# A change to a kernel

A Trainium2 kernel in Tile. Each change is traced through the code before it is run; then its result is given, and at the end why.

## The inputs

From the reference program:

~~~python
D_MODEL = 1024
BATCH = 1
SEQ = 512
DEPTH = 2
DEC_BATCH = 1
DEC_SEQ = 256
PAST_LEN = 128
HEAD_DIM = 64
A_WIDTH = D_MODEL // 2
A_HEADS = A_WIDTH // HEAD_DIM
B_WIDTH = D_MODEL - A_WIDTH
IN_AB = 3 * A_WIDTH + 3 * B_WIDTH
DILATED_BRANCHES = ((128, 1), (512, 4), (2048, 16))
CONV_WIDTH = 3
ROPE_THETA = 500000.0
ROPE_DIM = HEAD_DIM // 4
RWKV_HEAD = 64
RWKV_HEADS = D_MODEL // RWKV_HEAD
DECAY_LORA = 64
AAA_LORA = 64
GATE_LORA = 128
GN_EPS = 64e-5
N_MEM = 256
CA_HEADS = 4
CA_HEAD_DIM = D_MODEL // CA_HEADS
FF_RAW = -(-8 * D_MODEL // 3)
D_FF = -(-FF_RAW // 256) * 256
N_EVEN = (DEPTH + 1) // 2
N_ODD = DEPTH // 2
RMS_EPS = 1e-6
NEG_INF = -1e30
kernel_name = 'hybrid_dilated_conv_rwkv7_encoder'
~~~

The reference program's inputs, by name, type and shape:

~~~text
x_prompt: float32 [1, 512, 1024]
x_sample: float32 [1, 256, 1024]
mem_prompt: float32 [1, 256, 1024]
mem_sample: float32 [1, 256, 1024]
norm_mix: float32 [2, 1024]
norm_cross: float32 [2, 1024]
norm_mem: float32 [2, 1024]
norm_ffn: float32 [2, 1024]
norm_final: float32 [1024]
ab_w_in: float32 [1, 1024, 3072]
ab_w_out: float32 [1, 1024, 1024]
ab_conv: float32 [1, 3, 512]
rw_mu: float32 [1, 6, 1024]
rw_wr: float32 [1, 1024, 1024]
rw_wk: float32 [1, 1024, 1024]
rw_wv: float32 [1, 1024, 1024]
rw_wo: float32 [1, 1024, 1024]
rw_w0: float32 [1, 2, 1024]
rw_w1: float32 [1, 2, 1024, 64]
rw_w2: float32 [1, 2, 64, 1024]
rw_a0: float32 [1, 2, 1024]
rw_a1: float32 [1, 2, 1024, 64]
rw_a2: float32 [1, 2, 64, 1024]
rw_g1: float32 [1, 1024, 128]
rw_g2: float32 [1, 128, 1024]
rw_kk: float32 [1, 1024]
rw_ka: float32 [1, 1024]
rw_rk: float32 [1, 16, 64]
rw_lnx_w: float32 [1, 1024]
rw_lnx_b: float32 [1, 1024]
ca_wq: float32 [2, 1024, 1024]
ca_wkv: float32 [2, 1024, 2048]
ca_wo: float32 [2, 1024, 1024]
ffn_wgu: float32 [2, 1024, 5632]
ffn_wdown: float32 [2, 2816, 1024]
~~~

## The kernel

This version passes the check below. Parts that the changes do not touch are left out, as marked.

~~~python
from contextlib import ExitStack, contextmanager
import concourse.bass as bass
import concourse.tile as tile
from concourse import mybir
from concourse.masks import make_identity
F32 = mybir.dt.float32
F32R = mybir.dt.float32r
I32 = mybir.dt.int32
AF = mybir.ActivationFunctionType
OP = mybir.AluOpType
AX = mybir.AxisListType
PSUM = bass.MemoryType.PSUM
D = 1024
KT = 8
SP, SS = 512, 256
T = SP + SS
SEQS = ((0, SP), (SP, T))
NMEM = 256
DFF = 2816
RMS_EPS = 1e-6
class Net:
    def __init__(self, ctx, tc, a, xs=None):
        self.ctx, self.tc, self.nc, self.a = ctx, tc, tc.nc, a
# ... lines 24 to 47 stand in the diff
    def consts(self):
        nc, a = self.nc, self.a
        self.ident = self.cst.tile([128, 128], F32, name="ident")
        make_identity(nc, self.ident)
        self.ones = self.cst.tile([128, 128], F32, name="ones")
        nc.vector.memset(self.ones, 1.0)
        rows, self.col = [], {}
        for n in ("norm_mix", "norm_cross", "norm_mem", "norm_ffn", "norm_final", "rw_mu", "rw_w0", "rw_a0",
                  "rw_kk", "rw_ka", "rw_rk", "rw_lnx_w", "rw_lnx_b", "ab_conv"):
# ... lines 57 to 63 left out
            self.col[n] = len(rows)
            rows += [(n, r)] + [None] * (r - 1)
        n_rows = len(rows)
        self.par = self.cst.tile([128, n_rows], F32, name="par")
        for t0 in range(0, n_rows, 128):
            n = min(128, n_rows - t0)
            stage = self.tp.tile([128, 128], F32, name="pstage", bufs=1)
            for i, rr in enumerate(rows):
                if rr is None:
# ... lines 73 to 78 left out
                flat = bass.AP(tensor=f.tensor, offset=f.offset + (lo - i) * 128, ap=[[128, hi - lo], [1, 128]])
                nc.sync.dma_start(stage[lo - t0:hi - t0, :], flat)
            ps = self.psm.tile([128, 128], F32, name="sm")
            nc.tensor.transpose(ps[:, :n], stage[:n, :], self.ident[:n, :n])
            nc.vector.tensor_copy(self.par[:, t0:t0 + n], ps[:, :n])
    def p(self, name, i, m):
        c = self.col[name] + i * 8 + m
        return self.par[:, c:c + 1]
    def load_x(self, srcs):
        nc = self.nc
        for src, (s0, s1) in zip(srcs, SEQS):
            for t0 in range(s0, s1, 128):
                st = self.ph.tile([128, D], F32, name="xstage", bufs=3)
                nc.sync.dma_start(st, src[t0 - s0:t0 - s0 + 128, :])
                for h in range(2):
                    ps = self.psm.tile([128, 4, 128], F32, name="sm")
                    for i in range(4):
                        nc.tensor.transpose(ps[:, i, :], st[:, (4 * h + i) * 128:(4 * h + i + 1) * 128], self.ident)
                    for i in range(4):
                        nc.any.tensor_copy(self.x[4 * h + i][:, t0:t0 + 128], ps[:, i, :])
    def rsqrt(self, v, n, eps, scale):
        nc = self.nc
        w = self.tp.tile([128, 16], F32, name="rs_w")
        nc.vector.tensor_scalar(w[:, :n], v, scale, eps, op0=OP.mult, op1=OP.add)
        return self.rsqrt_of(w, n)
    def rsqrt_of(self, w, n):
        nc = self.nc
        y = self.tp.tile([128, 16], F32, name="rs_y")
        t = self.tp.tile([128, 16], F32, name="rs_t")
        b = self.tp.tile([128, 16], I32, name="rs_b")
        nc.vector.tensor_single_scalar(b[:, :n], w[:, :n].bitcast(I32), 1, op=OP.arith_shift_right)
        nc.vector.tensor_scalar(y[:, :n].bitcast(I32), b[:, :n], -1.0, float(0x5f3759df), op0=OP.mult, op1=OP.add)
        for _ in range(4):
            nc.vector.tensor_mul(t[:, :n], y[:, :n], y[:, :n])
            nc.vector.scalar_tensor_tensor(t[:, :n], t[:, :n], -0.5, w[:, :n], op0=OP.mult, op1=OP.mult)
            nc.vector.scalar_tensor_tensor(y[:, :n], t[:, :n], 1.5, y[:, :n], op0=OP.add, op1=OP.mult)
# ... lines 115 to 121 stand in the diff
            nc.tensor.transpose(ps[:, t * 128:(t + 1) * 128], bc[:, t, :], self.ident)
        r = self.nrm.tile([128, T], F32, name="rstd", bufs=2)
        nc.scalar.copy(r[:, :n * 128], ps[:, :n * 128])
        return r
    def rstd(self, acc, n=6):
        nc = self.nc
        ps = self.psm.tile([128, 8], F32, name="sm")
# ... lines 129 to 132 left out
    def split(self, src, g=None, n=T, tag="xs", bufs=16):
        nc = self.nc
        pool = self.xsp if tag == "xs" else self.ph
        hi = pool.tile([128, T], F32R, name=tag, bufs=bufs)
        lo = pool.tile([128, T], F32R, name=tag, bufs=bufs)
        if g is None:
            nc.scalar.copy(hi[:, :n], src)
            nc.vector.tensor_sub(lo[:, :n], src, hi[:, :n].bitcast(F32))
        else:
            nc.scalar.activation(hi[:, :n], src, AF.Copy, scale=g)
            nc.vector.scalar_tensor_tensor(lo[:, :n], src, g, hi[:, :n].bitcast(F32), op0=OP.mult, op1=OP.subtract)
        return hi[:, :n], lo[:, :n]
    def norm_in(self, name, l):
        nc = self.nc
# ... lines 147 to 153 stand in the diff
            else:
                nc.scalar.activation(sq, self.x[m], AF.Square)
                nc.vector.tensor_add(acc, acc, sq)
        return out, self.rstd(acc)
    def wcols(self, w, r0, nk, c0, n):
        nc = self.nc
# ... lines 160 to 166 left out
    def wsplit(self, raw, nk, g, cw):
        nc = self.nc
        for j in range(0, g, cw):
# ... lines 170 to 172 left out
            nc.scalar.copy(hi[:, :, :m], raw[:, :, j:j + m])
# ... lines 174 to 176 left out
    def mm(self, ps, w, xs, start=True, stop=True, seqs=SEQS):
        nc = self.nc
        hi, lo = w
        n = len(xs)
        for k in range(n):
            xh, xl = xs[k]
            wh, wl = hi[:, k, :], lo[:, k, :]
            for s0, s1 in seqs:
                nc.tensor.matmul(ps[:, s0:s1], lhsT=wh, rhs=xh[:, s0:s1], start=start and k == 0, stop=False)
                nc.tensor.matmul(ps[:, s0:s1], lhsT=wh, rhs=xl[:, s0:s1], start=False, stop=False)
                nc.tensor.matmul(ps[:, s0:s1], lhsT=wl, rhs=xh[:, s0:s1], start=False, stop=stop and k == n - 1)
    def ffn(self, l):
        nc = self.nc
        xs, rstd = self.norm_in("norm_ffn", l)
        gu, dn = self.a["ffn_wgu"][l], self.a["ffn_wdown"][l]
        for h0, h1 in ((0, 8), (8, 16), (16, 22)):
            hid = []
            for j in range(h0, h1, 2):
                wg = self.wcols(gu, 0, 8, j * 128, 256)
                wu = self.wcols(gu, 0, 8, DFF + j * 128, 256)
# ... lines 197 to 209 stand in the diff
                    hid.append(self.split(u, tag="hid", bufs=16))
            for m, w in enumerate(self.wcols(dn, h0 * 128, h1 - h0, 0, D)):
                ps = self.pmm.tile([128, T], F32, name="mm")
                self.mm(ps, w, hid)
                nc.vector.tensor_add(self.x[m], self.x[m], ps)
    def mem_kv(self, l):
        nc, a = self.nc, self.a
        ss = self.tp.tile([128, 4], F32, name="mss")
        st = []
        for t in range(4):
            st.append(self.mst.tile([128, D], F32, name="mst", bufs=4))
            nc.sync.dma_start(st[t], a[("mem_prompt", "mem_sample")[t // 2]][(t % 2) * 128:(t % 2) * 128 + 128, :])
            sq = self.mst.tile([128, D], F32, name="msq", bufs=1)
            nc.scalar.activation(sq, st[t], AF.Square, accum_out=ss[:, t:t + 1])
# ... lines 224 to 227 left out
        for m in range(KT):
            ps = self.psm.tile([128, 512], F32, name="sm")
            for t in range(4):
                nc.tensor.transpose(ps[:, t * 128:(t + 1) * 128], st[t][:, m * 128:(m + 1) * 128], self.ident)
            ms.append(self.split(ps, self.p("norm_mem", l, m), 512))
        K = self.kv.tile([128, KT, 512], F32, name="K")
        V = self.kv.tile([128, 4, D], F32, name="V")
        for m, w in enumerate(self.wcols(a["ca_wkv"][l], 0, 8, 0, 2 * D)):
            ps = self.pmm.tile([128, T], F32, name="mm")
            self.mm(ps, w, ms, seqs=((0, 512),))
            if m < KT:
# ... lines 239 to 245 stand in the diff
                nc.tensor.transpose(p2[:, t, :], v[:, t * 128:(t + 1) * 128], self.ident)
            nc.vector.tensor_copy(V[:, :, m * 128:(m + 1) * 128], p2)
        return K, V
    def ca(self, l, kv):
        nc, a = self.nc, self.a
        K, V = kv
        xs, rstd = self.norm_in("norm_cross", l)
        wq = self.wcols(a["ca_wq"][l], 0, 8, 0, D)
        for h in range(4):
            q = []
            for i in range(2):
                ps = self.pmm.tile([128, T], F32, name="mm")
                self.mm(ps, next(wq), xs)
                q.append(self.ph.tile([128, T], F32, name="q", bufs=3))
                nc.vector.tensor_mul(q[i], ps, rstd)
            pT = self.ph.tile([128, 2, T], F32, name="pT", bufs=1)
            for t2 in range(3):
                s = t2 // 2
                ps = self.psm.tile([128, 2, NMEM], F32, name="sm")
# ... lines 265 to 269 left out
                mx = self.tp.tile([128, 2], F32, name="mx")
                nc.vector.reduce_max(mx, ps, axis=AX.X, negate=True)
                nc.vector.tensor_scalar_mul(mx, mx, 1.0 / 16)
                p = self.ph.tile([128, 2, NMEM], F32, name="p", bufs=2)
                den = self.tp.tile([128, 2], F32, name="den")
                for i in range(2):
                    nc.scalar.activation(p[:, i], ps[:, i], AF.Exp, bias=mx[:, i:i + 1], scale=1.0 / 16,
# ... lines 277 to 280 left out
                p2 = self.psm.tile([128, 2, 2, 128], F32, name="sm")
                for i in range(2):
                    for f in range(2):
                        nc.tensor.transpose(p2[:, f, i, :], p[:, i, f * 128:(f + 1) * 128], self.ident)
                nc.scalar.copy(pT[:, :, t2 * 256:(t2 + 1) * 256], p2.rearrange("p f i t -> p f (i t)"))
            o = []
            for c in range(2):
                ps = self.pmm.tile([128, T], F32, name="mm")
                for s, (s0, s1) in enumerate(SEQS):
# ... lines 290 to 292 left out
                o.append(self.split(ps, tag="o", bufs=4))
            for m, w in enumerate(self.wcols(a["ca_wo"][l], h * 256, 2, 0, D)):
                ps = self.pmm.tile([128, T], F32, name="mm")
                self.mm(ps, w, o)
                nc.vector.tensor_add(self.x[m], self.x[m], ps)
    def mixer0_tables(self, pool):
# ... lines 299 to 307 left out
        ph = self.ph
# ... lines 309 to 315 left out
        for i, (win, dil) in enumerate(((128, 1), (512, 4), (2048, 16))):
# ... lines 317 to 328 left out
        nc.vector.tensor_scalar(self.mask, self.cnt, 0.0, -1e30, op0=OP.is_equal, op1=OP.mult)
    def mixer0(self):
        nc, a = self.nc, self.a
        w_in, w_out = a["ab_w_in"][0], a["ab_w_out"][0]
        rot, cnt, mask = self.rot, self.cnt, self.mask
        shuf = list(range(8, 16)) + list(range(8)) + list(range(16, 32))
        xs, rstd = self.norm_in("norm_mix", 0)
# ... lines 336 to 346 stand in the diff
            nc.vector.tensor_add(z, z, r)
            return z
        for p in range(4):
            k = rotary(proj(512 + p * 128, tag="qk", bufs=4))
            q = rotary(proj(p * 128, 0.125, tag="qk", bufs=4))
            v = proj(1024 + p * 128)
            V = self.ph.tile([128, 6, 128], F32, name="V0", bufs=2)
            for h in range(2):
                ps = self.psm.tile([128, 3, 128], F32, name="sm")
                for i in range(3):
                    nc.tensor.transpose(ps[:, i, :], v[:, (3 * h + i) * 128:(3 * h + i + 1) * 128], self.ident)
                nc.scalar.copy(V[:, 3 * h:3 * h + 3, :], ps)
            py = self.pmm.tile([128, T], F32, name="mm")
            for h in range(2):
                hs = slice(64 * h, 64 * h + 64)
                pts = [self.ph.tile([128, 4, 512], F32, name="pT0", bufs=1), self.ph.tile([128, 2, 256], F32, name="pT1", bufs=1)]
                for s, (s0, s1) in enumerate(SEQS):
                    n = s1 - s0
                    pT = pts[s]
                    for t in range(n // 128):
                        off = 384 - 128 * t
                        ps = self.psm.tile([128, 512], F32, name="sm")
                        nc.tensor.matmul(ps[:, :n], lhsT=q[hs, s0 + t * 128:s0 + t * 128 + 128], rhs=k[hs, s0:s1],
                                         start=True, stop=True)
                        e = self.ph.tile([128, 512], F32, name="e", bufs=3)
                        mx = self.tp.tile([128, 1], F32, name="mx0")
                        nc.vector.tensor_tensor_reduce(e[:, :n], ps[:, :n], mask[:, off:off + n], -1.0, 3e38,
                                                       OP.add, OP.min, mx)
                        nc.scalar.activation(e[:, :n], e[:, :n], AF.Exp, bias=mx, scale=-1.0)
                        den = self.tp.tile([128, 1], F32, name="den0")
                        nc.vector.tensor_tensor_reduce(e[:, :n], e[:, :n], cnt[:, off:off + n], 1.0, 0.0,
                                                       OP.mult, OP.add, den)
                        nc.vector.reciprocal(den, den)
                        nc.vector.tensor_scalar_mul(e[:, :n], e[:, :n], den)
                        p2 = self.psm.tile([128, 4, 128], F32, name="sm")
                        for i in range(n // 128):
                            nc.tensor.transpose(p2[:, i, :], e[:, i * 128:(i + 1) * 128], self.ident)
                        nc.scalar.copy(pT[:, :, t * 128:(t + 1) * 128], p2[:, :n // 128])
                    for i in range(n // 128):
                        nc.tensor.matmul(py[hs, s0:s1], lhsT=V[:, s0 // 128 + i, hs], rhs=pT[:, i, :],
                                         start=i == 0, stop=i == n // 128 - 1)
            ya = self.split(py, tag="y", bufs=8)
            cg = proj(2048 + p * 128)
            h = proj(2560 + p * 128)
            U = self.ph.tile([128, T + 4], F32, name="U")
            yb = proj(1536 + p * 128)
            for i, (s0, s1) in enumerate(SEQS):
                o = 1 + 2 * i
                nc.gpsimd.memset(U[:, s0 + o - 1:s0 + o], 0.0)
                nc.gpsimd.memset(U[:, s1 + o:s1 + o + 1], 0.0)
                nc.vector.tensor_mul(U[:, s0 + o:s1 + o], cg[:, s0:s1], h[:, s0:s1])
                nc.vector.tensor_scalar_mul(h[:, s0:s1], U[:, s0 + o:s1 + o], self.cw(1, p))
                nc.vector.scalar_tensor_tensor(h[:, s0:s1], U[:, s0 + o - 1:s1 + o - 1], self.cw(0, p), h[:, s0:s1],
                                               op0=OP.mult, op1=OP.add)
                nc.vector.scalar_tensor_tensor(h[:, s0:s1], U[:, s0 + o + 1:s1 + o + 1], self.cw(2, p), h[:, s0:s1],
                                               op0=OP.mult, op1=OP.add)
            nc.vector.tensor_mul(h, h, yb)
            ybs = self.split(h, tag="y", bufs=8)
            wa = self.wcols(w_out, p * 128, 1, 0, D)
            wb = self.wcols(w_out, 512 + p * 128, 1, 0, D)
            for m in range(KT):
                ps = self.pmm.tile([128, T], F32, name="mm")
# ... lines 409 to 414 left out
    def mixer1_tables(self, c):
# ... lines 416 to 418 left out
        self.tri = c.tile([128, 2, 128], F32, name="tri")
        for d in range(2):
            for r in range(2):
                for q in range(2):
                    strict = q == d
                    nc.vector.tensor_scalar(self.tri[64 * r:64 * r + 64, d, 64 * q:64 * q + 64],
# ... lines 425 to 438 left out
        self.ka = c.tile([128, 2, 8], F32, name="ka2")
        nc.vector.tensor_scalar(self.ka[:, 0, :], self.par[:, k0:k0 + 8], 0.5, None, op0=OP.mult)
        nc.vector.tensor_scalar(self.ka[:, 1, :], self.par[:, k0:k0 + 8], -0.5, 1.0, op0=OP.mult, op1=OP.add)
        self.half = c.tile([128, 4, 8], F32, name="half")
        for i, nm in enumerate(("rw_w0", "rw_a0")):
            k0 = self.col[nm]
            nc.vector.tensor_scalar(self.half[:, 2 * i:2 * i + 2, :].rearrange("p a b -> p (a b)"),
                                    self.par[:, k0:k0 + 16], 0.5, None, op0=OP.mult)
    def mixer1_proj(self, dram, lora):
        nc, a = self.nc, self.a
# ... lines 449 to 455 stand in the diff
                acc = self.nrm.tile([128, T], F32, name="acc", bufs=1)
                nc.scalar.activation(acc, self.x[m], AF.Square)
            else:
                nc.scalar.activation(sq, self.x[m], AF.Square)
                nc.vector.tensor_add(acc, acc, sq)
        rstd = self.rstd(acc)
        xn = []
        for m in range(KT):
            z = self.ph.tile([128, T + 4], F32, name=f"xn{m}")
            xn.append(z)
            for i, (s0, s1) in enumerate(SEQS):
# ... lines 467 to 469 left out
                n = z[:, s0 + o:s1 + o]
                nc.vector.scalar_tensor_tensor(n, self.x[m][:, s0:s1], self.p("norm_mix", 1, m), rstd[:, s0:s1],
                                               op0=OP.mult, op1=OP.mult)
                xx = self.x[m][:, s0:s1]
                nc.gpsimd.tensor_add(xx, z[:, s0 + o - 1:s1 + o - 1], z[:, s0 + o + 1:s1 + o + 1])
                nc.vector.scalar_tensor_tensor(xx, xx, 0.5, n, op0=OP.mult, op1=OP.subtract)
# ... lines 476 to 482 stand in the diff
                                                   xn[m][:, s0 + o:s1 + o], op0=OP.mult, op1=OP.add)
                out.append(self.split(t))
            return out
        def first(w, i):
            raw = self.wp.tile([128, KT, 128], F32, name="wraw", bufs=2)
            if len(w.shape) == 3:
# ... lines 489 to 492 left out
            ps = self.pmm.tile([128, T], F32, name="mm")
            self.mm(ps, next(self.wsplit(raw, KT, 128, 128)), mixed(i))
            return ps
        L = [lora.tile([128, T], F32, name=f"l{n}") for n in "wag"]
        nc.scalar.activation(L[2], first(a["rw_g1"][0], 5), AF.Tanh, scale=0.5)
        nc.vector.tensor_scalar(L[2], L[2], 0.5, 0.5, op0=OP.mult, op1=OP.add)
        nc.scalar.activation(L[0], first(a["rw_w1"][0], 1), AF.Tanh)
        nc.scalar.copy(L[1], first(a["rw_a1"][0], 4))
        rkv = {}
        for n, i, w in (("v", 3, "rw_wv"), ("k", 2, "rw_wk"), ("r", 0, "rw_wr")):
            xs = mixed(i)
# ... lines 504 to 510 stand in the diff
        return xsave, L, rkv
    def head_rsqrt(self, sq, eps, scale, clamp=None):
        nc = self.nc
        ps = self.psm.tile([128, 6, 2], F32, name="sm")
        for t in range(6):
            nc.tensor.matmul(ps[:, t, :], lhsT=sq[:, t * 128:(t + 1) * 128], rhs=self.blk[:, 0:128:64],
                             start=True, stop=True)
        w = self.tp.tile([128, 16], F32, name="rs_w")
        f = ps.rearrange("p t h -> p (t h)")
        if clamp is None:
            nc.vector.tensor_scalar(w[:, :12], f, scale, eps, op0=OP.mult, op1=OP.add)
# ... lines 522 to 547 stand in the diff
            cs = slice(128 * p, 128 * p + 128)
            for i, n in enumerate(("rw_w2", "rw_a2")):
# ... lines 550 to 569 stand in the diff
                        nc.tensor.matmul(ps[:, s0:s1], lhsT=w2[rows, i, :], rhs=L[i][rows, s0:s1], start=True, stop=True)
                    th = t6("th")
                    nc.scalar.activation(th[:, ::-1] if d else th, ps, AF.Tanh, scale=0.5, bias=self.half[:, 2 * i + d, p:p + 1])
                    return th
                rv = (lambda t: t[:, ::-1]) if d else (lambda t: t)
                sg = second(0)
# ... lines 576 to 600 stand in the diff
                BK.append(bk)
            nc.gpsimd.tensor_mul(ks, ks, r)
            rk = self.tp.tile([128, 128], F32, name="rk")
            nc.vector.tensor_scalar_mul(rk, self.blk, self.p("rw_rk", 0, p))
# ... lines 605 to 634 stand in the diff
            tmp = ph.tile([128, 256], F32, name="lt2", bufs=1)
# ... lines 636 to 676 stand in the diff
            for q, i in order:
                s = i + 8 * q
                cd = steps[s]
# ... lines 680 to 689 stand in the diff
                P = C[:, 0:256].rearrange("p (d v) -> p d v", d=2)
                U = C[:, 256:384]
# ... lines 692 to 738 stand in the diff
            y = t6("y")
            nc.scalar.copy(y, ps)
            ps = self.pmm.tile([128, T], F32, name="mm")
            for s0, s1 in SEQS:
                nc.tensor.matmul(ps[:, s0:s1], lhsT=self.blk, rhs=y[:, s0:s1], start=True, stop=True)
            nc.vector.scalar_tensor_tensor(y, ps, -1.0 / 64, y, op0=OP.mult, op1=OP.add)
            sq = t6("ysq")
# ... lines 746 to 760 stand in the diff
            ps = self.pmm.tile([128, T], F32, name="mm")
            self.mm(ps, w, z)
            nc.vector.tensor_add(self.x[m], self.x[m], ps)
# ... lines 764 to 780 stand in the diff
        for m in range(KT):
# ... lines 782 to 788 stand in the diff
        for m in range(KT):
            nc.vector.scalar_tensor_tensor(self.x[m], self.x[m], self.p("norm_final", 0, m), rstd, op0=OP.mult, op1=OP.mult)
    def store_x(self, outs):
        nc = self.nc
        for out, (s0, s1) in zip(outs, SEQS):
            for t0 in range(s0, s1, 128):
                st = self.ph.tile([128, D], F32, name="xstage", bufs=3)
                for h in range(2):
                    ps = self.psm.tile([128, 4, 128], F32, name="sm")
                    for i in range(4):
                        nc.tensor.transpose(ps[:, i, :], self.x[4 * h + i][:, t0:t0 + 128], self.ident)
                    nc.any.tensor_copy(st[:, h * 512:(h + 1) * 512], ps)
                nc.sync.dma_start(out[t0 - s0:t0 - s0 + 128, :], st)
def go(n, xs, ys, subs, final=False):
    with n.dense(), n.phase():
        n.load_x(xs)
    for l, sub in subs:
        if sub == "mix" and l == 0:
            with n.dense(), n.tc.tile_pool(name="m0c", bufs=1) as m0c:
# ... lines 808 to 813 left out
        elif sub == "ca":
            with n.dense(), n.tc.tile_pool(name="kv", bufs=1) as n.kv:
                with n.tc.tile_pool(name="mst", bufs=1) as n.mst:
                    kv = n.mem_kv(l)
                with n.phase():
                    n.ca(l, kv)
        elif sub == "ffn":
            with n.dense(), n.phase():
                n.ffn(l)
    with n.dense(), n.phase():
# ... lines 824 to 829 stand in the diff
    ang = inv[:, None] * np.arange(SP, dtype=np.float32)[None, :]
    rot = np.zeros((2, 128, SP), np.float32)
    rot[0] = 1.0
    for h in (0, 64):
        rot[0, h:h + 8] = rot[0, h + 8:h + 16] = np.cos(ang)
        rot[1, h:h + 8] = -np.sin(ang)
# ... lines 836 to 838 left out
def kernel(**inputs):
# ... lines 840 to 849 left out
    ys = [nc.dram_tensor(f"out_{i}_dram", (1, n, D), F32, kind="ExternalOutput").ap() for i, n in enumerate((SP, SS))]
# ... lines 851 to 854 left out
~~~

## The check

Each version is built for the chip and then run in the instruction-level simulator with its race detector on. The run must end, and the outputs must be finite and agree with the reference within bounds. A version can fail by a data race, a semaphore race, a deadlock, NaN or inf, wrong values, a read of memory that it has not written, or a refusal by the build. The simulator fills memory that was never written with NaN and refuses most reads of bytes that still belong to an earlier tile. Tile gives a tile its slot at its first write; tiles of one tag take their slots in the order in which the code first writes them, while other ready work may be reordered; a deadlock over slots is found when the kernel is built. The race detector takes semaphore waits and drains, with what follows from them, as order. Queue order serves between TensorE's matmuls and transposes, except in the row-tile case below; on another engine it does not order a compute instruction's write after an earlier compute instruction's read, whatever the distance. It also counts as data races, when nothing orders them, two engines on one PSUM bank and 32-partition quadrant, reads included; two matmuls from different row tiles of one tiling mode into one bank and quadrant; and two Pool instructions in which different Q7 cores both read or both write the same 16 partitions, the cores being counted from each operand's start partition. A wait on an engine's compute instruction covers its earlier compute instructions. Most reads of SBUF or PSUM bytes last written under another tensor's name are refused, padding included.

## Change 1, to the kernel above

~~~diff
--- before.py
+++ after.py
@@ -24,24 +24,34 @@
         nc = self.nc
         pool = lambda name, bufs=1, **kw: ctx.enter_context(tc.tile_pool(name=name, bufs=bufs, **kw))
         self.cst = pool("cst")
-        self.res = pool("res")
         self.tp = pool("tp", 2)
-        self.x = [self.res.tile([128, T], F32, name=f"x{m}") for m in range(KT)]
+        self.open_x()
         with self.dense():
             self.consts()
+    def big(self, name):
+        pool, n = self.bigs
+        return pool.tile([128, 12 * 65], F32, name=name, tag="t", bufs=n)[:, :T]
+    def open_x(self):
+        self.res = self.tc.tile_pool(name="res", bufs=1, side="right")
+        pool = self.res.__enter__()
+        self.x = [pool.tile([128, T], F32, name=f"x{m}") for m in range(KT)]
+    def close_x(self):
+        self.res.__exit__(None, None, None)
+        self.x = None
     @contextmanager
     def dense(self):
         with ExitStack() as c:
-            pool = lambda name, bufs=1, **kw: c.enter_context(self.tc.tile_pool(name=name, bufs=bufs, **kw))
+            pool = lambda name, bufs=1, **kw: c.enter_context(self.tc.tile_pool(name=name, bufs=bufs, reuse_waits="tile", **kw))
             self.wp = pool("wp", 2)
             self.xsp = pool("xsp")
             self.nrm = pool("nrm")
+            self.bigs = pool("bigs"), 6
             self.pmm = pool("pmm", 3, space=PSUM)
             self.psm = pool("psm", 2, space=PSUM)
             yield
     @contextmanager
     def phase(self, name="ph"):
-        with self.tc.tile_pool(name=name, bufs=1) as p:
+        with self.tc.tile_pool(name=name, bufs=1, reuse_waits="tile") as p:
             old, self.ph = getattr(self, "ph", None), p
             yield p
             self.ph = old
@@ -115,7 +125,7 @@
         return y
     def spread(self, y, n):
         nc = self.nc
-        bc = self.tp.tile([128, 6, 128], F32, name="bc", tag="t", bufs=6)
+        bc = self.big("bc").rearrange("p (t c) -> p t c", t=6)
         nc.vector.tensor_copy(bc[:, :n], y[:, :n].unsqueeze(2).to_broadcast([128, n, 128]))
         ps = self.pmm.tile([128, T], F32, name="mm")
         for t in range(n):
@@ -147,7 +157,7 @@
         out, acc = [], None
         for m in range(KT):
             out.append(self.split(self.x[m], self.p(name, l, m)))
-            sq = self.tp.tile([128, T], F32, name="sq", tag="t", bufs=6)
+            sq = self.big("sq")
             if acc is None:
                 acc = self.nrm.tile([128, T], F32, name="acc", bufs=1)
                 nc.scalar.activation(acc, self.x[m], AF.Square)
@@ -197,13 +207,13 @@
                 for i in range(2):
                     pg = self.pmm.tile([128, T], F32, name="mm")
                     self.mm(pg, next(wg), xs)
-                    g = self.tp.tile([128, T], F32, name="g", tag="t", bufs=6)
+                    g = self.big("g")
                     nc.vector.tensor_mul(g, pg, rstd)
-                    th = self.tp.tile([128, T], F32, name="th", tag="t", bufs=6)
+                    th = self.big("th")
                     nc.scalar.activation(th, g, AF.Tanh, scale=0.5)
                     pu = self.pmm.tile([128, T], F32, name="mm")
                     self.mm(pu, next(wu), xs)
-                    u = self.tp.tile([128, T], F32, name="u", tag="t", bufs=6)
+                    u = self.big("u")
                     nc.vector.scalar_tensor_tensor(u, pu, 0.5, rstd, op0=OP.mult, op1=OP.mult)
                     nc.vector.tensor_mul(u, u, g)
                     nc.vector.scalar_tensor_tensor(u, th, 1.0, u, op0=OP.add, op1=OP.mult)
@@ -239,7 +249,7 @@
                 nc.scalar.copy(K[:, m, :], ps[:, :512])
                 continue
             m -= KT
-            v = self.tp.tile([128, 512], F32, name="vT", tag="t", bufs=6)
+            v = self.big("vT")[:, :512]
             nc.scalar.copy(v, ps[:, :512])
             p2 = self.psm.tile([128, 4, 128], F32, name="sm")
             for t in range(4):
@@ -336,11 +346,11 @@
         def proj(col, scale=1.0, tag="t", bufs=6):
             ps = self.pmm.tile([128, T], F32, name="mm")
             self.mm(ps, next(self.wcols(w_in, 0, 8, col, 128)), xs)
-            z = (self.tp if tag == "t" else self.ph).tile([128, T], F32, name="z", tag=tag, bufs=bufs)
+            z = self.big("z") if tag == "t" else self.ph.tile([128, T], F32, name="z", tag=tag, bufs=bufs)
             nc.vector.scalar_tensor_tensor(z, ps, scale, rstd, op0=OP.mult, op1=OP.mult)
             return z
         def rotary(z):
-            r = self.tp.tile([128, T], F32, name="r", tag="t", bufs=6)
+            r = self.big("r")
             nc.vector.stream_shuffle(r, z, shuf)
             nc.vector.tensor_mul(r, r, rot[1])
             nc.gpsimd.tensor_mul(z, z, rot[0])
@@ -449,7 +459,7 @@
         acc = None
         xsave = []
         for m in range(KT):
-            sq = self.tp.tile([128, T], F32, name="sq", tag="t", bufs=6)
+            sq = self.big("sq")
             xsave.append(dram.tile([128, T], F32, name=f"xsave{m}"))
             nc.sync.dma_start(xsave[m], self.x[m])
             if acc is None:
@@ -476,7 +486,7 @@
         def mixed(i):
             out = []
             for m in range(KT):
-                t = self.tp.tile([128, T], F32, name="xi", tag="t", bufs=6)
+                t = self.big("xi")
                 for j, (s0, s1) in enumerate(SEQS):
                     o = 1 + 2 * j
                     nc.vector.scalar_tensor_tensor(t[:, s0:s1], self.x[m][:, s0:s1], self.p("rw_mu", i, m),
@@ -504,7 +514,7 @@
             for m, wc in enumerate(self.wcols(a[w][0], 0, 8, 0, D)):
                 ps = self.pmm.tile([128, T], F32, name="mm")
                 self.mm(ps, wc, xs)
-                t = self.tp.tile([128, T], F32, name="pt", tag="t", bufs=6)
+                t = self.big("pt")
                 nc.scalar.copy(t, ps)
                 rkv[n, m] = dram.tile([128, T], F32, name=f"{n}{m}")
                 nc.sync.dma_start(rkv[n, m], t)
@@ -522,26 +532,34 @@
         else:
             nc.vector.tensor_scalar(w[:, :12], f, clamp, None, op0=OP.max)
         y = self.rsqrt_of(w, 12)
-        bc = self.tp.tile([128, 6, 2, 64], F32, name="bc2", tag="t", bufs=6)
+        bc = self.big("bc2").rearrange("p (t h c) -> p t h c", t=6, h=2)
         nc.vector.tensor_copy(bc, y[:, :12].rearrange("p (t h) -> p t h", h=2).unsqueeze(3).to_broadcast([128, 6, 2, 64]))
         out = self.pmm.tile([128, T], F32, name="mm")
         for t in range(6):
             nc.tensor.transpose(out[:, t * 128:(t + 1) * 128], bc[:, t].rearrange("p h c -> p (h c)"), self.ident)
         return out
-    def mixer1_scan(self, L, rkv):
+    def mixer1_scan(self, L, rkv, zs):
         nc, a, ph = self.nc, self.a, self.ph
         KAPPA = 0.6065306597126334
         NC_ = 12
-        t6 = lambda name: self.tp.tile([128, T], F32, name=name, tag="t", bufs=6)
+        self.bigs = ph, 8
+        t6 = self.big
         c12 = lambda t: t.rearrange("p (c t) -> p c t", c=NC_)
-        S = {}
+        flat = lambda t: t.rearrange("p a t -> p (a t)")
+        lohi = [slice(0, 64), slice(64, 128)]
+        steps = [(s, s + 4) if s < 8 else (s, s - 8) for s in range(NC_)]
+        X_ = [ph.tile([128, 24, 64], F32, name=f"X{i}") for i in range(2)]
+        XL = ph.tile([128, 32, 32], F32, name="XL")
+        nc.vector.memset(XL, 0.0)
+        for X in X_:
+            nc.vector.memset(X, 0.0)
         for p in range(KT):
             io = {}
             for n in ("k", "r"):
                 io[n] = ph.tile([128, T], F32, name="io" + n, bufs=1)
                 nc.sync.dma_start(io[n], rkv[n, p])
             k, r = io["k"], io["r"]
-            v2 = ph.tile([128, NC_, 2, 64], F32, name="v2", bufs=1)
+            v2 = ph.tile([128, NC_, 2, 64], F32, name="v2", bufs=2)
             v = v2[:, :, 1, :]
             nc.sync.dma_start(v, c12(rkv["v", p]))
             w2 = ph.tile([128, 3, 128], F32, name="w2r", bufs=2)
@@ -550,20 +568,20 @@
                 for d in range(2):
                     nc.sync.dma_start(w2[64 * d:64 * d + 64, i, :], a[n][0, d][:, cs])
             nc.sync.dma_start(w2[:, 2, :], a["rw_g2"][0][:, cs])
-            nc.gpsimd.tensor_copy(v2[:, 0:8, 0, :], v[:, 0:8, :][:, ::-1, ::-1])
-            nc.gpsimd.tensor_copy(v2[:, 8:12, 0, :], v[:, 8:12, :][:, ::-1, ::-1])
+            nc.scalar.copy(v2[:, 0:8, 0, :], v[:, 0:8, :][:, ::-1, ::-1])
+            nc.scalar.copy(v2[:, 8:12, 0, :], v[:, 8:12, :][:, ::-1, ::-1])
             kk = t6("kk")
             nc.scalar.activation(kk, k, AF.Copy, scale=self.p("rw_kk", 0, p))
             sq = t6("kksq")
             nc.scalar.activation(sq, kk, AF.Square)
             rn = self.head_rsqrt(sq, 0.0, 1.0, 1e-24)
-            kkn = ph.tile([128, T], F32, name="kkn", bufs=1)
-            nc.vector.tensor_mul(kkn, kk, rn)
+            nkk = t6("nkk")
+            nc.vector.scalar_tensor_tensor(nkk, kk, -1.0, rn, op0=OP.mult, op1=OP.mult)
             AR, BK = [], []
             dec = ph.tile([128, 2, NC_], F32, name="dec", bufs=2)
-            ks = ph.tile([128, T], F32, name="ks", bufs=1)
+            ks = None
             for d in range(2):
-                rows = slice(64 * d, 64 * d + 64)
+                rows = lohi[d]
                 def second(i):
                     ps = self.pmm.tile([128, T], F32, name="mm")
                     for s0, s1 in SEQS:
@@ -576,25 +594,25 @@
                 nc.vector.tensor_scalar(sg, sg, 0.5, 0.5, op0=OP.mult, op1=OP.add)
                 cu = t6("cu")
                 nc.vector.tensor_tensor_scan(cu, self.head0.rearrange("p c t -> p (c t)"), sg, 0.0, OP.mult, OP.add)
-                E = ph.tile([128, NC_, 65], F32, name="E", bufs=1)
-                nc.gpsimd.memset(E[:, :, 0:1], 1.0)
+                E = ph.tile([128, NC_ * 65], F32, name="E", tag="t", bufs=8).rearrange("p (c t) -> p c t", c=NC_)
+                nc.vector.memset(E[:, :, 0:1], 1.0)
                 nc.scalar.activation(E[:, :, 1:65], c12(cu), AF.Exp, scale=-KAPPA)
                 Ei = t6("Ei")
                 nc.scalar.activation(Ei, cu, AF.Exp, scale=KAPPA)
-                nc.gpsimd.tensor_copy(dec[:, d, :], E[:, :, 64])
+                nc.vector.tensor_copy(dec[:, d, :], E[:, :, 64])
                 ar = ph.tile([128, NC_, 2, 64], F32, name=f"ar{d}", bufs=2)
                 bk = ph.tile([128, NC_, 2, 64], F32, name=f"bk{d}", bufs=1)
-                nc.vector.scalar_tensor_tensor(ar[:, :, d, :], c12(rv(kkn)), -1.0, E[:, :, 0:64], op0=OP.mult, op1=OP.mult)
+                nc.gpsimd.tensor_mul(ar[:, :, d, :], c12(rv(nkk)), E[:, :, 0:64])
                 nc.gpsimd.tensor_mul(ar[:, :, 1 - d, :], c12(rv(r)), E[:, :, 1:65])
                 th = second(1)
                 ka = t6("kka")
-                nc.vector.scalar_tensor_tensor(ka, th, 1.0, rv(kkn), op0=OP.add, op1=OP.mult)
-                nc.vector.scalar_tensor_tensor(bk[:, :, d, :], c12(ka), 0.5, c12(Ei), op0=OP.mult, op1=OP.mult)
-                nc.vector.tensor_scalar(th, th, self.ka[:, 0, p:p + 1], self.ka[:, 1, p:p + 1], op0=OP.mult, op1=OP.add)
-                nc.gpsimd.tensor_mul(th, th, rv(k))
+                nc.vector.scalar_tensor_tensor(ka, th, 1.0, rv(nkk), op0=OP.add, op1=OP.mult)
+                nc.vector.scalar_tensor_tensor(bk[:, :, d, :], c12(ka), -0.5, c12(Ei), op0=OP.mult, op1=OP.mult)
+                nc.scalar.activation(th, th, AF.Identity, scale=self.ka[:, 0, p:p + 1], bias=self.ka[:, 1, p:p + 1])
+                nc.vector.tensor_mul(th, th, rv(k))
                 nc.vector.tensor_mul(bk[:, :, 1 - d, :], c12(th), c12(Ei))
                 if d == 0:
-                    nc.gpsimd.tensor_copy(ks, th)
+                    ks = th
                 else:
                     nc.gpsimd.tensor_add(ks, ks, th[:, ::-1])
                 AR.append(ar)
@@ -605,30 +623,34 @@
             ps = self.pmm.tile([128, T], F32, name="mm")
             for s0, s1 in SEQS:
                 nc.tensor.matmul(ps[:, s0:s1], lhsT=rk, rhs=ks[:, s0:s1], start=True, stop=True)
-            bv = ph.tile([128, T], F32, name="bv", bufs=1)
+            bv = ph.tile([128, T], F32, name="bv", bufs=2)
             nc.vector.tensor_mul(c12(bv), c12(ps), v)
-            G, BT = [], []
-            steps = [(s, s + 4) if s < 8 else (s, s - 8) for s in range(NC_)]
-            XL = ph.tile([128, 32, 32], F32, name="XL", bufs=1)
-            nc.gpsimd.memset(XL[:, 24:32, :], 0.0)
+            Gp = ph.tile([128, 8, 2, 2, 128], F32, name="Gp", bufs=2)
+            Gs = ph.tile([128, 4, 2, 2, 128], F32, name="Gs", bufs=1)
+            G = [Gp[:, s] for s in range(8)] + [Gs[:, s] for s in range(4)]
             for s, cd in enumerate(steps):
-                ps = self.pg.tile([128, 2, 4, 128], F32, name="pg")
                 for h in range(2):
+                    ps = self.pg.tile([128, 2, 128], F32, name="pg")
                     for d in range(2):
-                        hs = slice(64 * h, 64 * h + 64)
-                        nc.tensor.matmul(ps[:, h, d, :], lhsT=BK[d][hs, cd[d]].rearrange("p a t -> p (a t)"),
-                                         rhs=AR[d][hs, cd[d]].rearrange("p a t -> p (a t)"), start=True, stop=True)
-                for d in range(2):
-                    nc.tensor.transpose(ps[:, 0, 2 + d, :], BK[d][:, cd[d]].rearrange("p a t -> p (a t)"), self.ident)
-                g = ph.tile([128, 2, 2, 128], F32, name="G", bufs=14)
-                nc.vector.tensor_mul(g, ps[:, :, 0:2, :], self.tri.unsqueeze(1).to_broadcast([128, 2, 2, 128]))
-                G.append(g)
-                for q in range(4):
-                    d, f = q // 2, (q % 2) * 32
-                    qs = slice(32 * q, 32 * q + 32)
-                    nc.gpsimd.tensor_copy(XL[qs, 2 * s:2 * s + 2, :], g[qs, :, d, 64 * d + f:64 * d + f + 32])
-                bt = ph.tile([128, 2, 128], F32, name="BT", bufs=13)
-                nc.scalar.copy(bt, ps[:, 0, 2:4, :])
+                        nc.tensor.matmul(ps[:, d, :], lhsT=flat(BK[d][lohi[h], cd[d]]), rhs=flat(AR[d][lohi[h], cd[d]]),
+                                         start=True, stop=True)
+                    nc.vector.tensor_mul(G[s][:, h], ps, self.tri)
+            for q in range(4):
+                d, f = q // 2, (q % 2) * 32
+                qs = slice(32 * q, 32 * q + 32)
+                for g, u, n in ((Gp, 0, 8), (Gs, 16, 4)):
+                    nc.scalar.copy(XL[qs, u:u + 2 * n, :].rearrange("p (s h) i -> p s h i", h=2),
+                                   g[qs, :, :, d, 64 * d + f:64 * d + f + 32])
+            BT = []
+            for d in range(2):
+                nc.gpsimd.tensor_mul(BK[d].rearrange("p c a t -> p c (a t)"), BK[d].rearrange("p c a t -> p c (a t)"),
+                                     dec[:, d, :].unsqueeze(2).to_broadcast([128, NC_, 128]))
+            for s, cd in enumerate(steps):
+                ps = self.psm.tile([128, 2, 128], F32, name="sm")
+                for d in range(2):
+                    nc.tensor.transpose(ps[:, d, :], flat(BK[d][:, cd[d]]), self.ident)
+                bt = ph.tile([128, 2, 128], F32, name="BT", bufs=16)
+                nc.scalar.copy(bt, ps)
                 BT.append(bt)
             ln = ph.tile([128, 32, 32], F32, name="lane", bufs=1)
             nc.vector.transpose(ln, XL.rearrange("p u i -> p i u"))
@@ -636,41 +658,37 @@
             for j in range(1, 31):
                 n = 31 - j
                 m = tmp[:, :n * j].rearrange("p (i c) -> p i c", c=j)
-                e = nc.vector
-                e.tensor_mul(m, ln[:, j + 1:, j:j + 1].to_broadcast([128, n, j]), ln[:, j:j + 1, 0:j].to_broadcast([128, n, j]))
-                e.tensor_add(ln[:, j + 1:, 0:j], ln[:, j + 1:, 0:j], m)
-            nc.gpsimd.memset(ln.rearrange("p i j -> p (i j)")[:, 0:1024:33], 1.0)
-            X = ph.tile([128, 24, 64], F32, name="X", bufs=2)
+                nc.vector.tensor_mul(m, ln[:, j + 1:, j:j + 1].to_broadcast([128, n, j]), ln[:, j:j + 1, 0:j].to_broadcast([128, n, j]))
+                nc.vector.tensor_add(ln[:, j + 1:, 0:j], ln[:, j + 1:, 0:j], m)
+            nc.vector.memset(ln.rearrange("p i j -> p (i j)")[:, 0:1024:33], 1.0)
+            X = X_[p % 2]
             X1 = ph.tile([128, 32, 32], F32, name="X1", bufs=1)
             xt = XL
             nc.vector.transpose(xt.rearrange("p u i -> p i u"), ln)
             nc.vector.transpose(X1.rearrange("p u j -> p j u"), ln.rearrange("p i j -> p j i"))
             for q in range(4):
                 qs, f = slice(32 * q, 32 * q + 32), (q % 2) * 32
-                nc.gpsimd.tensor_copy(X[qs, 0:24, f:f + 32], xt[qs, 0:24, :])
-                if f:
-                    nc.gpsimd.memset(X[qs, 0:24, 0:32], 0.0)
-            Y = ph.tile([128, 24, 32], F32, name="Y", bufs=1)
+                nc.vector.tensor_copy(X[qs, :, f:f + 32], xt[qs, 0:24, :])
+            Y = ln[:, 0:24, :]
+            quart = lambda d, i: slice(64 * d + 32 * i, 64 * d + 32 * i + 32)
             ps = self.pmm.tile([128, 24, 32], F32, name="mm")
             for s in range(NC_):
                 for d in range(2):
-                    q0, q1 = slice(64 * d, 64 * d + 32), slice(64 * d + 32, 64 * d + 64)
                     for h in range(2):
-                        nc.tensor.matmul(ps[q1, 2 * s + h, :], lhsT=G[s][q0, h, d, 64 * d + 32:64 * d + 64], rhs=X1[q0, 2 * s + h, :],
-                                         start=True, stop=True, tile_position=(64 * d, 64 * d + 32))
+                        nc.tensor.matmul(ps[quart(d, 1), 2 * s + h, :], lhsT=G[s][quart(d, 0), h, d, quart(d, 1)],
+                                         rhs=X1[quart(d, 0), 2 * s + h, :], start=True, stop=True,
+                                         tile_position=(64 * d, 64 * d + 32))
             for d in range(2):
-                q1 = slice(64 * d + 32, 64 * d + 64)
-                nc.scalar.copy(Y[q1], ps[q1])
+                nc.scalar.copy(Y[quart(d, 1)], ps[quart(d, 1)])
             ps = self.pmm.tile([128, 24, 32], F32, name="mm")
             for s in range(NC_):
                 for d in range(2):
-                    q0, q1 = slice(64 * d, 64 * d + 32), slice(64 * d + 32, 64 * d + 64)
                     for h in range(2):
-                        nc.tensor.matmul(ps[q0, 2 * s + h, :], lhsT=Y[q1, 2 * s + h, :], rhs=xt[q1, 2 * s + h, :],
-                                         start=True, stop=True, tile_position=(64 * d + 32, 64 * d))
+                        nc.tensor.matmul(ps[quart(d, 0), 2 * s + h, :], lhsT=Y[quart(d, 1), 2 * s + h, :],
+                                         rhs=xt[quart(d, 1), 2 * s + h, :], start=True, stop=True,
+                                         tile_position=(64 * d + 32, 64 * d))
             for d in range(2):
-                q0 = slice(64 * d, 64 * d + 32)
-                nc.scalar.copy(X[q0, 0:24, 32:64], ps[q0])
+                nc.scalar.copy(X[quart(d, 0), :, 32:64], ps[quart(d, 0)])
             yt = ph.tile([128, NC_, 128], F32, name="yt", bufs=1)
             order = [(q, i) for i in range(8) for q in ((0, 1) if i < 4 else (0,))]
             st = [None, None]
@@ -680,10 +698,9 @@
                 g, bt = G[s], BT[s]
                 uv = ph.tile([128, 2, 128], F32, name="UV", bufs=4)
                 ps = self.psm.tile([128, 128], F32, name="sm")
-                nc.tensor.transpose(ps, v2[:, s].rearrange("p a t -> p (a t)"), self.ident)
-                for d in range(2):
-                    vr = slice(64 - 64 * d, 128 - 64 * d)
-                    nc.scalar.copy(uv[vr, d, :], ps[vr, :])
+                nc.tensor.transpose(ps, flat(v2[:, s]), self.ident)
+                for d in range(2):
+                    nc.scalar.copy(uv[lohi[1 - d], d, :], ps[lohi[1 - d], :])
                 last = i == (7, 3)[q]
                 S0 = st[q]
                 C = self.pc.tile([128, 512], F32, name="C")
@@ -692,47 +709,41 @@
                 Sp = C[:, 384:512].rearrange("p (d v) -> p d v", d=2)
                 def mm(o, lhsT, rhs, start=False):
                     nc.tensor.matmul(o, lhsT=lhsT, rhs=rhs, start=start, stop=False, skip_group_check=True)
+                for d in range(2):
+                    for h in range(2):
+                        mm(P[lohi[d], d, lohi[h]], g[lohi[1 - d], h, d, lohi[d]], uv[lohi[1 - d], d, lohi[h]], h == 0)
                 if S0 is not None:
                     for d in range(2):
-                        mm(P[:, d, :], AR[d][:, cd[d]].rearrange("p a t -> p (a t)"), S0[:, d, :], d == 0)
-                a_ = [slice(0, 64), slice(64, 128)]
-                for d in range(2):
-                    kr, tr = a_[1 - d], a_[d]
+                        mm(P[:, d, :], flat(AR[d][:, cd[d]]), S0[:, d, :])
+                R = ph.tile([128, 128], F32, name="R", bufs=3)
+                nc.scalar.copy(R[lohi[0]], P[lohi[0], 0, :])
+                nc.vector.tensor_copy(R[lohi[1]], P[lohi[1], 1, :])
+                for d in range(2):
                     for h in range(2):
-                        hs = a_[h]
-                        mm(P[tr, d, hs], g[kr, h, d, tr], uv[kr, d, hs], S0 is None and h == 0)
-                R = ph.tile([128, 128], F32, name="R", bufs=3)
-                for d in range(2):
-                    nc.scalar.copy(R[a_[d]], P[a_[d], d, :])
-                for d in range(2):
+                        mm(U[lohi[d], lohi[h]], X[lohi[d], 2 * s + h, :], R[lohi[d], lohi[h]])
+                nc.scalar.copy(uv[lohi[0], 0, :], U[lohi[0]])
+                nc.vector.tensor_copy(uv[lohi[1], 1, :], U[lohi[1]])
+                if not last:
                     for h in range(2):
-                        mm(U[a_[d], a_[h]], X[a_[d], 2 * s + h, :], R[a_[d], a_[h]])
-                for d in range(2):
-                    nc.scalar.copy(uv[a_[d], d, :], U[a_[d]])
-                if not last:
-                    for d in range(2):
-                        for h in range(2):
-                            mm(Sp[a_[h], d, :], bt[:, d, a_[h]], uv[:, d, a_[h]])
+                        for d in range(2):
+                            mm(Sp[lohi[h], d, :], bt[:, d, lohi[h]], uv[:, d, lohi[h]])
                     S1 = ph.tile([128, 2, 128], F32, name="S", bufs=4)
                     if S0 is None:
                         nc.gpsimd.memset(S1, 0.0)
+                        for h in range(2):
+                            nc.vector.tensor_copy(S1[lohi[h], :, lohi[h]], Sp[lohi[h]])
                     else:
                         for d in range(2):
-                            nc.gpsimd.tensor_scalar_mul(S1[:, d, :], S0[:, d, :], dec[:, d, cd[d]:cd[d] + 1])
-                    for d in range(2):
+                            nc.gpsimd.tensor_mul(S1[:, d, :], S0[:, d, :], dec[:, d, cd[d]:cd[d] + 1].to_broadcast([128, 128]))
                         for h in range(2):
-                            o = S1[a_[h], d, a_[h]]
-                            nc.vector.scalar_tensor_tensor(o, Sp[a_[h], d, :], dec[a_[h], d, cd[d]:cd[d] + 1], o,
-                                                           op0=OP.mult, op1=OP.add)
+                            nc.vector.tensor_add(S1[lohi[h], :, lohi[h]], S1[lohi[h], :, lohi[h]], Sp[lohi[h]])
                     st[q] = S1
                 for d in range(2):
-                    tr = a_[1 - d]
                     for h in range(2):
-                        mm(P[tr, d, a_[h]], g[:, h, d, tr], uv[:, d, a_[h]])
-                for d in range(2):
-                    tr = a_[1 - d]
+                        mm(P[lohi[1 - d], d, lohi[h]], g[:, h, d, lohi[1 - d]], uv[:, d, lohi[h]])
+                for d in range(2):
                     nat = cd[0] if d == 0 else 11 - cd[1]
-                    nc.scalar.copy(yt[tr, nat, :], P[tr, d, :])
+                    nc.scalar.copy(yt[lohi[1 - d], nat, :], P[lohi[1 - d], d, :])
             ps = self.pmm.tile([128, T], F32, name="mm")
             for c in range(NC_):
                 nc.tensor.matmul(ps[:, 64 * c:64 * c + 64], lhsT=yt[:, c, :], rhs=self.fold, start=True, stop=True)
@@ -746,15 +757,20 @@
             nc.scalar.activation(sq, y, AF.Square)
             rn = self.head_rsqrt(sq, 64e-5, 1.0 / 64)
             nc.vector.tensor_mul(y, y, rn)
-            nc.vector.tensor_scalar(y, y, self.p("rw_lnx_w", 0, p), self.p("rw_lnx_b", 0, p), op0=OP.mult, op1=OP.add)
+            nc.scalar.activation(y, y, AF.Identity, scale=self.p("rw_lnx_w", 0, p), bias=self.p("rw_lnx_b", 0, p))
             nc.gpsimd.tensor_add(y, y, bv)
             ps = self.pmm.tile([128, T], F32, name="mm")
             for s0, s1 in SEQS:
                 nc.tensor.matmul(ps[:, s0:s1], lhsT=w2[:, 2, :], rhs=L[2][:, s0:s1], start=True, stop=True)
-            nc.vector.tensor_mul(self.x[p], y, ps)
-    def mixer1_out(self, xsave):
-        nc = self.nc
-        z = [self.split(self.x[m]) for m in range(KT)]
+            nc.vector.tensor_mul(y, y, ps)
+            nc.sync.dma_start(zs[p], y)
+    def mixer1_out(self, xsave, zs):
+        nc = self.nc
+        z = []
+        for m in range(KT):
+            t = self.big("zt")
+            nc.sync.dma_start(t, zs[m])
+            z.append(self.split(t))
         for m in range(KT):
             nc.sync.dma_start(self.x[m], xsave[m])
         for m, w in enumerate(self.wcols(self.a["rw_wo"][0], 0, 8, 0, D)):
@@ -764,17 +780,20 @@
     def mixer1(self):
         tc = self.tc
         with tc.tile_pool(name="spill", bufs=1, space=bass.MemoryType.DRAM) as dram:
+            zs = [dram.tile([128, T], F32, name=f"zs{m}") for m in range(KT)]
             with tc.tile_pool(name="lora", bufs=1) as lora:
                 self.mixer1_tables(lora)
                 with self.dense(), self.phase():
                     xsave, L, rkv = self.mixer1_proj(dram, lora)
+                self.close_x()
                 with ExitStack() as c:
-                    pool = lambda name, bufs: c.enter_context(tc.tile_pool(name=name, bufs=bufs, space=PSUM))
-                    self.pmm, self.psm, self.pc, self.pg = pool("pw", 1), pool("ps2", 1), pool("pc", 3), pool("pgp", 1)
+                    pool = lambda name, bufs: c.enter_context(tc.tile_pool(name=name, bufs=bufs, space=PSUM, reuse_waits="tile"))
+                    self.pmm, self.psm, self.pc, self.pg = pool("pw", 1), pool("ps2", 1), pool("pc", 3), pool("pgp", 2)
                     with self.phase():
-                        self.mixer1_scan(L, rkv)
+                        self.mixer1_scan(L, rkv, zs)
+                self.open_x()
             with self.dense():
-                self.mixer1_out(xsave)
+                self.mixer1_out(xsave, zs)
     def final_norm(self):
         nc = self.nc
         acc = self.nrm.tile([128, T], F32, name="acc", bufs=1)
@@ -782,7 +801,7 @@
             if m == 0:
                 nc.scalar.activation(acc, self.x[m], AF.Square)
             else:
-                sq = self.tp.tile([128, T], F32, name="sq", tag="t", bufs=6)
+                sq = self.big("sq")
                 nc.scalar.activation(sq, self.x[m], AF.Square)
                 nc.vector.tensor_add(acc, acc, sq)
         rstd = self.rstd(acc)
@@ -824,6 +843,7 @@
         if final:
             n.final_norm()
         n.store_x(ys)
+    n.close_x()
 def shape_constants():
     import numpy as np
     inv = (np.float32(500000.0) ** (np.float32(-2.0) * np.arange(8, dtype=np.float32) / np.float32(16))).astype(np.float32)
~~~

### Trace

1. Hunks in order.
- `__init__`/`big`/`open_x`: `res` moves to a closable right-side pool. Tag `t` moves to `bigs`, 6 slots of [128,780]. `reuse_waits="tile"` is added.
- `spread` to `mixer1_proj`, `head_rsqrt`, `final_norm`: `tp` tiles become `big` views.
- Scan head: tag `t` in `ph` with 8 slots, persistent `X_`/`XL`, `v2` bufs 2, `nkk`, `ks = th`, and `E` joins tag `t`.
- G block: `Gp`/`Gs`, `pg` [128,2,128] per (s,h), ScalarE copies into `XL`, `BK` scaled by `dec`, `BT` bufs 16.
- Inverse: `Y` aliases `ln`.
- Recurrence: matmul order in `C`, copy engines, `S1` update.
- Tail: `zs` spill, `close_x`/`open_x`, `pgp` bufs 2.

2. PSUM banks in the scan: `pw` 3072 B is 2 banks, `ps2` 1, `pc` 3, `pgp` 2×1024 B padded to 2 banks. The total is 8 of 8. In `pg`, both matmuls of one tile read rows `lohi[h]`, so they share a row tile, and each h has its own tile.

3. SBUF per partition in the scan phase, in bytes:
- t 24960, X 12288, XL 4096, io 6144, v2 12288, w2r 3072, dec 192
- ar 24576, bk 12288, bv 6144, Gp 32768, Gs 8192, BT 16384
- lane 4096, lt2 1024, X1 4096, yt 6144, UV 4096, R 1536, S 4096

The sum is 188480. `L` adds 9216, `tri` 1024, `head0` up to 3072, and `cst`, `tp`, `blk`, `fold` a few KiB each at most, giving roughly 207000 against about 212992. The omitted table lines (425–438) prevent an exact total, so a refusal for space cannot be shown.

4. Slots of tag `t`, one p, 8 slots. Does any write need a slot that only a later write frees?
- kk, sq, bc2, nkk are allocated first. sq, bc2 and kk die once nkk is written.
- d=0 allocates sg, cu, E, Ei, th, ka. With nkk that is 7 at most, and all but nkk and th (now `ks`) die within d=0.
- d=1 has nkk, ks and six more: 8 at worst. sg dies after the scan and cu after Ei, both before th is written.
- The tail has y, ysq, bc2.

The live set never exceeds 8, so no slot cycle forms.

5. Values before the recurrence. `nkk = -kk*rn`, so `ar = nkk*E` equals the old `-kkn*E`. `ka = (th+1)*nkk` times -0.5 restores the old sign. `ks = th` is read by the `bk` multiply before `tensor_add(ks, ks, ...)` changes it, and Tile orders the two on one tile. `BK` is scaled in place after the G matmuls read it. Old: `S1 = S0*dec + Sp*dec`, with the scalar on `Sp`'s partition (the key channel). New: `bt`'s free index is that same channel and is already scaled by `dec[:, d, c]` with c = `cd[d]`. The two forms agree.

6. Who writes what is read?
- `XL[:,24:32]` is zeroed once. Later it is rewritten by `transpose(xt..., ln)` with the identity lanes, finite and unused beyond u=24.
- `X[q1,:,0:32]` is zeroed once at the head and no later line writes it.
- `Y[q1]` is written into `ln` after both transposes read `ln`. Only `Y[quart(d,1)]` is read.
- `zs[p]` is written before `big("zt")` loads it.
- The reopened `x` is written by the `xsave` DMA before the add.

7. First trip, q=0, i=0, `S0` None. The opening matmuls are `mm(P[lohi[d], d, lohi[h]], g[lohi[1-d],...], ..., h == 0)`.
- d=0: rows 64–127, output partitions 0–63, columns 0:128.
- d=1: rows 0–63, output partitions 64–127, columns 128:256.

The row tiles differ but the quadrants are disjoint. Each start clears only its own two quadrants, as the Trainium skill page "PSUM — Partial Sum Buffer" describes. h=1 then lands on clear bits and overwrites.

8. Middle trip, i=1, `S0` set. `mm(P[:, d, :], flat(AR...), S0[:, d, :])` has no start.
- For d=0, partitions 0–63 have set bits and accumulate. Partitions 64–127, columns 0:128, were cleared by the d=1 start and are overwritten.
- d=1 mirrors this.
- These are full-array matmuls, a different tiling mode from the 64-row ones.
- U (256:384) and Sp (384:512) find clear bits. In the new order h, d, Sp d=0 and d=1 use different columns, all with K=128.

The bits are right.

9. Copies out of `C`. `nc.scalar.copy(R[lohi[0]], P[lohi[0],0,:])` reads quadrants 0–1. `nc.vector.tensor_copy(R[lohi[1]], P[lohi[1],1,:])` reads quadrants 2–3. They are disjoint, and Tile tracks same-bank pairs of engines in a tile.

10. Row tiles on one quadrant: the U matmuls `mm(U[lohi[d], lohi[h]], X[lohi[d],...], R[lohi[d], lohi[h]])` use rows `lohi[d]` and write partitions `lohi[d]`. The opening matmuls used rows `lohi[1-d]` on the same partitions of the same bank, in the same 64×64 mode. The Trainium skill page "TensorE: Matmul & The Clock Gate" gives program order for matmuls, but the check excludes it across row tiles, so a semaphore chain is needed for each pair.
- Order of issue: A0,A1 (d=0, quadrants 0–1, rows hi), then B0,B1 (d=1, quadrants 2–3, rows lo), then U00,U01 (rows lo, quadrants 0–1), then U10,U11 (rows hi, quadrants 2–3).
- U0x conflicts with A. U00 reads `R[lohi[0]]`, written by the ScalarE copy, which reads `P[lohi[0],0,:]` and so waits for A1. The chain closes.
- U1x conflicts with B. U10 reads `R[lohi[1]]`, written by the VectorE copy, which reads what B1 wrote. The chain closes.
- U01 and U11 follow their waiting predecessors in the same row tile.

Across trips, a reused `C` slot waits for release of the tile that held it, whose last accesses are the `yt` copies.

11. Same-engine neighbours. Each Pool instruction that remains works on full 128-partition operands from partition 0, so each core keeps its own 16 partitions. The partition-offset Pool copies are removed. In `tensor_add(S1[...], S1[...], Sp[...])` one input is in PSUM, which is allowed. `activation(... AF.Identity, scale=ptr, bias=ptr)` takes per-partition pointers, which is legal. The last trip (`last`) skips Sp and `S1` only.

12. Pool lifetime. `close_x` releases `res` while `lora` and `spill` are open, and `open_x` reopens it inside `lora`, which closes first. `side="right"` puts it apart from the others. How the builder treats this nesting is not in the printed lines, and the Trainium skill does not say. The `xsave` DMA reads are accesses of the `x` tiles and gate their release.

13. Weighing. No printed line gives a certain fault. The open risks are, in order, builder handling of `reuse_waits` and the right-side pool, the tight SBUF total, and row-tile ordering in `C`. The riskiest access is U10 into quadrants 2–3 after B from the other row tile. It is closed by `nc.vector.tensor_copy(R[lohi[1]], P[lohi[1], 1, :])`. The forecast is a pass, with moderate confidence.

Verdict before the run: it passes the check (chance of passing: 57 in 100).

### Result

The version deadlocked.

~~~text
DeadlockException: Deadlock detected!
Tile v2_13360 (needed by I-13361, InstDMACopy from kernel.py::564) is waiting for a slot of tag 'v2' (without tag= or offset=, a tile's tag is its name) of pool 'ph' (bufs=2); all of that tag's slots are held by v2_11486, v2_12423.
Tile w2r_13362 (needed by I-13363, InstDMACopy from kernel.py::569) is waiting for a slot of tag 'w2r' (without tag= or offset=, a tile's tag is its name) of pool 'ph' (bufs=2); all of that tag's slots are held by w2r_11488, w2r_12425.
Tile iok_13356 (needed by I-13357, InstDMACopy from kernel.py::560) is waiting for a slot of tag 'iok' (without tag= or offset=, a tile's tag is its name) of pool 'ph' (bufs=1); all of that tag's slots are held by iok_12419.
Tile ior_13358 (needed by I-13359, InstDMACopy from kernel.py::560) is waiting for a slot of tag 'ior' (without tag= or offset=, a tile's tag is its name) of pool 'ph' (bufs=1); all of that tag's slots are held by ior_12421.
Tile rk_14409 (needed by I-14410, InstTensorScalarPtr from kernel.py::622) is waiting for a slot of tag 'rk' (without tag= or offset=, a tile's tag is its name) of pool 'tp' (bufs=2); all of that tag's slots are held by rk_12535, rk_13472.
Tile C_12054 (needed by I-12055, InstMatmult from kernel.py::711) is waiting for a slot of tag 'C' (without tag= or offset=, a tile's tag is its name) of pool 'pc' (bufs=3); all of that tag's slots are held by C_11952, C_11985, C_12018.
Tile sm_12122 (needed by I-12123, InstMatmult from kernel.py::701) is waiting for a slot of tag 'sm' (without tag= or offset=, a tile's tag is its name) of pool 'ps2' (bufs=1); all of that tag's slots are held by sm_12086.
Tile UV_12085 (needed by I-12088, InstTensorCopy from kernel.py::703) is waiting for a slot of tag 'UV' (without tag= or offset=, a tile's tag is its name) of pool 'ph' (bufs=4); all of that tag's slots are held by UV_11947, UV_11980, UV_12013, UV_12049.
[cut]
~~~

## Trying a fix

The printed lines show p's recurrence stuck: C_12054 waits for C_11952, C_11985 and C_12018, while sm_12122, UV_12085 and v2_13360 queue behind. The message is cut, so the first blocked tile is unseen. The change names its persistent tiles `f"X{i}"`, giving "X0" and "X1", in pool `ph` with one slot each. The old line `X1 = ph.tile([128, 32, 32], F32, name="X1", bufs=1)` then shares tag X1. The head's memset takes that slot for `X_[1]`, which is used until p = 7. The p = 0 inverse cannot write its own `X1`, so the matmuls into `Y` and `X` wait, then the U matmuls and the release of `C`. The persistent pair needs tags of its own; more slots would only hide the name clash. No other printed scan name collides.

~~~diff
--- before.py
+++ after.py
@@ -549,5 +549,5 @@
         lohi = [slice(0, 64), slice(64, 128)]
         steps = [(s, s + 4) if s < 8 else (s, s - 8) for s in range(NC_)]
-        X_ = [ph.tile([128, 24, 64], F32, name=f"X{i}") for i in range(2)]
+        X_ = [ph.tile([128, 24, 64], F32, name=f"Xp{i}") for i in range(2)]
         XL = ph.tile([128, 32, 32], F32, name="XL")
         nc.vector.memset(XL, 0.0)
~~~

With tags Xp0 and Xp1, each p's `X1` gets its own slot, released after the matmuls that read it, so the inverse and the recurrence can proceed. SBUF grows by 4096 bytes per partition against the merged tag; step 3's 188480 already counts both tiles, yet the full total is tight. A race or wrong value that the deadlock hid is the other risk. A pass is likely. Chance of passing: 82 in 100.

The patched version passed the check.

The run confirms that separate tags end the deadlock and that the patched version fits and agrees with the reference; it was not run on a chip. The patch cures the fault, adds no order and keeps the whole change, for 4096 bytes more per partition. Renaming the per-trip `X1` instead would also separate the tags.

## Why change 1 failed

The deciding rule is printed in the message: without `tag=` or `offset=`, a tile's tag is its name. Tiles of one tag in one pool share its slots, and a slot passes on only after the last use of the tile that holds it.

Before the change the inverse tile was `name="X", bufs=2`, allocated in each trip, so the inner `X1` had its tag alone.

On a chip. The build stops while the instructions are being ordered, so no program exists and nothing reaches a chip.

The trace in hindsight. Step 4 asked the right question, "Does any write need a slot that only a later write frees?", but only for tag `t`. No step expanded `name=f"X{i}"`.

Step 3 listed "X 12288" and "X1 4096" as separate allocations, assuming distinct tags. Its sum of 188480 adds up, but it describes the patched version. With the shared tag it is 184384.

Step 6 checked who writes `X[q1,:,0:32]` and not which slot it holds. Both `ph.tile` lines are printed in the diff, with `X = X_[p % 2]` directly above `name="X1", bufs=1`. A list of the tag names in `ph` would have shown one slot with a tile live across all eight trips.

Step 13's "No printed line gives a certain fault" does not hold: those two lines give one. The risks ranked there (`reuse_waits`, the right-side pool, SBUF space, row tiles in `C`) stand unchanged in the patched version, except that its space is the larger sum, and it passes the check.

To carry over. When a change adds tiles with generated names or lifts tiles out of a loop, expand each name and compare it with every other name or `tag=` in the same pool, since an untagged tile's tag is its name. A tile that lives across the loop and shares a one-slot tag with a per-trip tile it depends on deadlocks at build.
